# A change to a kernel

A Trainium2 kernel in Tile. Each change is traced through the code before it is run; then its result is given, and at the end why.

## The inputs

From the reference program:

~~~python
D_MODEL = 1024
BATCH = 1
SEQ = 2048
DEPTH = 2
GRID_W = 64
CTX_LEN = 256
N_MIXERS = 2
RMS_EPS = 1e-6
RW_HEAD = 64
RW_WIDTH = D_MODEL
RW_HEADS = RW_WIDTH // RW_HEAD
W_LORA = 64
A_LORA = 64
RW_IN_COLS = 4 * RW_WIDTH + 2 * (W_LORA + A_LORA)
RW_MIX_COLS = 3 * RW_WIDTH + 2 * (W_LORA + A_LORA)
GN_EPS = 64e-5
DA_HEADS = 8
DA_HEAD = 64
DA_VHEAD = 2 * DA_HEAD
DA_QW = DA_HEADS * 2 * DA_HEAD
DA_VW = DA_HEADS * DA_VHEAD
DA_GW = DA_VW
DA_IN_COLS = 2 * DA_QW + DA_VW + DA_GW
SUBLN_EPS = 1e-5
ROPE_THETA = 10000.0
ROPE_FREQS = DA_HEAD // 4
Q_BLOCK = 128
N_A = (DEPTH + 1) // 2
N_B = DEPTH // 2
kernel_name = "hybrid_rwkv7_diffattn_prefix_flow_block"
_drawn_inputs = setup_inputs
def setup_inputs(seed: int = 0) -> dict:
    key = jax.random.key(seed)
    ks = jax.random.split(key, 26)
    f32 = jnp.float32
    nrm = lambda k, shape, s: jax.random.normal(k, shape, f32) * s
    D = D_MODEL
    return {
        "x": nrm(ks[0], (BATCH, SEQ, D), 1.0),
        "c": nrm(ks[1], (BATCH, D), 1.0),
        "ctx": nrm(ks[2], (BATCH, CTX_LEN, D), 1.0),
        "c_ctx": nrm(ks[3], (D,), 1.0),
        "ada_w": nrm(ks[4], (DEPTH, D, 3 * D), 0.5 * D ** -0.5),
        "ada_b": nrm(ks[5], (DEPTH, 3 * D), 0.02),
        "norm_g": 1.0 + nrm(ks[6], (DEPTH, D), 0.02),
        "rw_in": nrm(ks[7], (N_A, D, RW_IN_COLS), D ** -0.5),
        "rw_mu": jax.random.uniform(ks[8], (N_A, RW_MIX_COLS), f32),
        "rw_w0": jax.random.uniform(ks[9], (N_A, 2, RW_WIDTH), f32, minval=-6.0, maxval=-1.0),
        "rw_w2": nrm(ks[10], (N_A, 2, W_LORA, RW_WIDTH), 0.1 * W_LORA ** -0.5),
        "rw_a0": nrm(ks[11], (N_A, 2, RW_WIDTH), 0.1),
        "rw_a2": nrm(ks[12], (N_A, 2, A_LORA, RW_WIDTH), 0.1 * A_LORA ** -0.5),
        "rw_kk": 0.85 + nrm(ks[13], (N_A, RW_WIDTH), 0.05),
        "rw_ka": 1.0 + nrm(ks[14], (N_A, RW_WIDTH), 0.05),
        "rw_rk": nrm(ks[15], (N_A, RW_HEADS, RW_HEAD), 0.1),
        "rw_gn_g": 1.0 + nrm(ks[16], (N_A, RW_WIDTH), 0.02),
        "rw_gn_b": nrm(ks[17], (N_A, RW_WIDTH), 0.02),
        "rw_out": nrm(ks[18], (N_A, RW_WIDTH, D), RW_WIDTH ** -0.5),
        "da_in": nrm(ks[19], (N_B, D, DA_IN_COLS), D ** -0.5),
        "da_qn": 1.0 + nrm(ks[20], (N_B, DA_HEAD), 0.02),
        "da_kn": 1.0 + nrm(ks[21], (N_B, DA_HEAD), 0.02),
        "da_lam": nrm(ks[22], (N_B, 4, DA_HEAD), 0.1),
        "da_subln": 1.0 + nrm(ks[23], (N_B, DA_VHEAD), 0.02),
        "da_out": nrm(ks[24], (N_B, DA_VW, D), DA_VW ** -0.5),
    }
def setup_inputs(seed=0):
    import zlib
    import numpy as np
    out = dict(_drawn_inputs(seed))
    spreads = {}
    factors = {'norm_g': 6.375,
     'rw_w2': 63.92,
     'rw_a0': 7.344,
     'rw_a2': 7.547,
     'rw_gn_g': 64.0,
     'rw_gn_b': 64.0,
     'da_qn': 56.609,
     'da_kn': 64.0,
     'da_lam': 8.0,
     'da_subln': 64.0,
     'rw_kk': 8.0}
    for name, (base, spread) in spreads.items():
        noise = np.random.default_rng([zlib.crc32(name.encode()), seed]).standard_normal(out[name].shape)
        drawn = base * np.exp(spread * noise) if base else spread * noise
        out[name] = jnp.asarray(drawn.astype(out[name].dtype))
    for name, factor in factors.items():
        out[name] = (out[name] * factor).astype(out[name].dtype)
    return out
~~~

## The kernel

This version passes the check below. Parts that the changes do not touch are left out, as marked.

~~~python
import itertools
import math
from contextlib import ExitStack, contextmanager
import numpy as np
import concourse.bass as bass
import concourse.tile as tile
from concourse import mybir
from concourse.masks import make_identity
F32 = mybir.dt.float32
F32R = mybir.dt.float32r
I32 = mybir.dt.int32
AF = mybir.ActivationFunctionType
ALU = mybir.AluOpType
AX = mybir.AxisListType
PSUM = bass.MemoryType.PSUM
DRAM = bass.MemoryType.DRAM
D = 1024
NCTX = 256
NLAT = 2048
T = NCTX + NLAT
KT = 8
CH = 64
NCH = T // CH
NPAIR = 8
HALF_DECAY = 0.5 * math.exp(-0.5)
LAM_INIT = 0.8 - 0.6 * math.exp(-0.3)
RSQRT_SEED = float(0x5F3759DF)
def bcast(ap, dim, n):
    ap = ap.unsqueeze(dim)
    shape = list(ap.shape)
    shape[dim] = n
    return ap.broadcast_to(shape)
# ... lines 33 to 35 left out
def in_order(k, *engines):
# ... lines 37 to 40 left out
    for ins in k.nc.cur_bb.bb.instructions[start:]:
        if ins.engine in engines:
            if ins.engine in last:
                k.tc.add_manual_dep(
# ... lines 45 to 48 left out
def rsqrt_steps(k, pool, s, n, tag, out=None, spread=None):
    nc = k.nc
    p = s.shape[0]
    y = pool.tile([p, n], F32, name=f"{tag}_y")
    t = pool.tile([p, n], F32, name=f"{tag}_t")
    nc.vector.tensor_scalar(y.bitcast(I32), s.bitcast(I32), -0.5, RSQRT_SEED, op0=ALU.mult, op1=ALU.add)
    for it in range(3):
        nc.vector.tensor_tensor(t, y, y, op=ALU.mult)
        nc.vector.scalar_tensor_tensor(t, t, -0.5, s, op0=ALU.mult, op1=ALU.mult)
        if it == 2 and out is not None:
            nc.vector.scalar_tensor_tensor(
                out, bcast(t, 2, spread), 1.5, bcast(y, 2, spread), op0=ALU.add, op1=ALU.mult)
            y = out
        else:
            nc.vector.scalar_tensor_tensor(y, t, 1.5, y, op0=ALU.add, op1=ALU.mult)
        yield y
def rsqrt(*args, **kwargs):
    for y in rsqrt_steps(*args, **kwargs):
        pass
    return y
def split_evac(k, dst_h, dst_l, ps):
    k.nc.scalar.copy(dst_h, ps)
    k.nc.vector.tensor_tensor(dst_l, ps, dst_h.bitcast(F32), op=ALU.subtract)
VEC_A = [("ada_b", 0, 24), ("ada_b", 1, 24), ("norm_g", 0, 8), ("norm_g", 1, 8), ("rw_mu", 0, 26),
         ("rw_w0", 0, 16), ("rw_a0", 0, 16)]
VEC_B = [("rw_kk", 0, 8), ("rw_ka", 0, 8), ("rw_rk", 0, 8), ("rw_gn_g", 0, 8), ("rw_gn_b", 0, 8),
         ("c", 0, 8), ("c_ctx", None, 8), ("da_subln", 0, 1)]
def setup(k, st):
    nc, tc, I = k.nc, k.tc, k.I
    con = st.enter_context(tc.tile_pool(name="con", bufs=1))
    k.con = con
    ident = con.tile([128, 128], F32, name="ident")
    make_identity(nc, ident)
    k.ident = ident
    with tc.tile_pool(name="p0", bufs=1) as p0, tc.tile_pool(name="p0w", bufs=3) as p0w, \
            tc.tile_pool(name="p0ps", bufs=2, space=PSUM) as pps:
        vecs = []
        for tag, lst in (("va", VEC_A), ("vb", VEC_B)):
            rows = p0.tile([128, 128], F32, name=f"rows_{tag}")
# ... lines 88 to 97 left out
            ps = pps.tile([128, 512], F32, name="ps")
            nc.tensor.transpose(ps[:, :128], rows, ident)
            v = con.tile([128, 128], F32, name=tag)
# ... lines 101 to 106 left out
        cv = con.tile([128, KT, 2], F32, name="cv")
        k.cv = cv
        th = p0.tile([128, KT], F32, name="th")
# ... lines 110 to 113 left out
    k.mod = [con.tile([128, 24, 2], F32, name=f"mod{layer}") for layer in range(2)]
# ... lines 115 to 133 left out
    cs = slice(4 * lo, 4 * hi)
# ... lines 135 to 140 left out
def gate_rows(k, layer, which, pool, psum, name):
    nc = k.nc
    ones = pool.tile([128, 128], F32, name="ones")
    nc.vector.memset(ones, 1.0)
    out = pool.tile([128, D], F32, name=name)
    for half in range(2):
        ps = psum()
        for j in range(4):
            dg = pool.tile([128, 128], F32, name="dg", bufs=2)
# ... lines 150 to 154 left out
def norm_rows(k, pool, x, junk):
    nc = k.nc
    ss = pool.tile([128, 1], F32, name="nm_ss")
    nc.scalar.activation(junk.rearrange("p a b -> p (a b)"), x, AF.Square, accum_out=ss)
    nc.vector.tensor_scalar(ss, ss, 1.0 / D, 1e-6, op0=ALU.mult, op1=ALU.add)
    rs = rsqrt(k, pool, ss, 1, "nm")
    nc.vector.tensor_scalar(x, x, rs, None, op0=ALU.mult)
# ... lines 162 to 177 left out
GROUPS = (
# ... lines 179 to 181 left out
)
def src_rows(k, t0, n):
    if t0 < NCTX:
        return k.I["ctx"][0, t0:t0 + n, :]
    return k.I["x"][0, t0 - NCTX:t0 - NCTX + n, :]
def phase1(k):
    nc, tc, I, S = k.nc, k.tc, k.I, k.S
    vec = k.vec
    with ExitStack() as st:
        pool = lambda name, bufs, **kw: st.enter_context(tc.tile_pool(name=name, bufs=bufs, **kw))
# ... lines 192 to 198 left out
        def cvec(name, like):
            return c1.tile([128, like.shape[1]], F32, name=name)
        def derived(name, src, a, b):
            t = cvec(name, src)
            nc.vector.tensor_scalar(t, src, a, b, op0=ALU.mult, op1=ALU.add)
            return t
# ... lines 205 to 214 left out
        bd = c1.tile([128, 128], F32, name="bd")
# ... lines 216 to 218 left out
        bd2 = c1.tile([128, 2], F32, name="bd2")
# ... lines 220 to 222 left out
        smask = c1.tile([128, 13, 64], F32, name="smask")
# ... lines 224 to 227 left out
        for d in range(2):
            e = c1.tile([128, 12, 65], F32, name=f"E1_{d}")
            nc.vector.memset(e[:, :, 0:1] if d == 0 else e[:, :, 64:65], 1.0)
            E1s.append(e)
        bank = lambda pool, name: lambda: pool.tile([128, 512], F32, name=name)
        mmb, msb, uqb = bank(mm, "mmps"), bank(ms, "msps"), bank(uq, "uqps")
        v3 = lambda t: t.rearrange("p (a b) -> p a b", b=64)
        def prepare(i, pool, share):
            x = pool.tile([128, D], F32, name="x")
            nc.sync.dma_start(out=x, in_=src_rows(k, 128 * i, 128))
            h = pool.tile([128, KT, 128], F32, name="ht")
            norm_rows(k, pool, x, h)
            yield
            flip_mod(k, 0, 1 if 128 * i < NCTX else 0, mmb, x, h, share)
            if 128 * i + 127 >= GROUPS[1][1][0][1]:
                nc.sync.dma_start(out=S["ht"][:, :, 128 * i:128 * i + 128], in_=h)
            yield h
        hH = hp.tile([128, KT, 772], F32R, name="hH")
        hL = hp.tile([128, KT, 772], F32R, name="hL")
        with tc.tile_pool(name="p1a", bufs=3) as wa, tc.tile_pool(name="p1f", bufs=7) as xf:
            first = [prepare(i, xf, 4) for i in range(7)]
            acc = [uqb()]
            for j, _ in enumerate(modulation(k, 0, 0, 4, 4, lambda: wa.tile([128, 2048], F32, name="ada"), acc,
                                             lambda: wa.tile([2, 512], F32, name="modrow"), msb)):
# ... lines 252 to 263 left out
        sp = pool("p1s", 1)
        def load_group(g):
            ew, loads, zeros, segs = GROUPS[g]
            for kt in range(KT):
                raw = (xp.tile([128, D], F32, name="x") if kt % 2 == 0 else
                       xp.tile([128, KT, 128], F32, name="ht").rearrange("p a b -> p (a b)"))
                for c in zeros:
                    nc.gpsimd.memset(raw[:, c:c + 1], 0.0)
                for c, t, n in loads:
                    nc.sync.dma_start(out=raw[:, c:c + n], in_=S["ht"][:, kt, t:t + n])
                split_evac(k, hH[:, kt, :ew], hL[:, kt, :ew], raw[:, :ew])
# ... lines 275 to 277 left out
        def weights():
            for col in columns:
                wr = wp.tile([128, KT, 128], F32, name="wr", bufs=1)
                nc.sync.dma_start(out=wr, in_=I["rw_in"][0][:, col:col + 128].rearrange("(a p) c -> p a c", p=128))
                wH = wp.tile([128, KT, 128], F32R, name="wH")
                wL = wp.tile([128, KT, 128], F32R, name="wL")
                split_evac(k, wH, wL, wr)
                ready.append((col, wH, wL))
                return
        def project(col):
            at, wH, wL = ready.pop()
            assert at == col
            weights()
            acc = [mmb() for _ in blocks]
            for kt in range(KT):
                for wt, ht, last in ((wH, hH, False), (wH, hL, False), (wL, hH, True)):
                    for a, (b0, b1) in zip(acc, blocks):
                        nc.tensor.matmul(a[:, :b1 - b0], wt[:, kt, :], ht[:, kt, b0:b1],
                                         start=(kt == 0 and wt is wH and ht is hH), stop=(kt == KT - 1 and last))
            return acc
        def shifted(acc, mi, name, bufs=None):
            U = up.tile([128, 772], F32, name="U")
            for a, (b0, b1) in zip(acc, blocks):
                nc.scalar.copy(U[:, b0:b1], a[:, :b1 - b0])
            m = up.tile([128, 768], F32, name=name, bufs=bufs)
# ... lines 303 to 311 left out
        def streams(d, g, p, pc, thw, tha, kk, km, rm, uks):
# ... lines 313 to 320 left out
            E2 = up.tile([128, 12, 64], F32, name="E2", bufs=1)
            nc.scalar.activation(E2, c3, AF.Exp, scale=-1.0)
            nc.vector.tensor_copy(k.dec[:, d, 12 * g:12 * g + 12, p], E1[:, :, 64] if d == 0 else E1[:, :, 0])
            QR = up.tile([128, 12, 2, 64], F32, name="QR")
            BK = up.tile([128, 12, 2, 64], F32, name="BK")
            nc.vector.tensor_tensor(QR[:, :, d, :], v3(kk), excl, op=ALU.mult)
            nc.vector.tensor_tensor(QR[:, :, 1 - d, :], v3(rm), incl, op=ALU.mult)
            uk = up.tile([128, 768], F32, name="uk")
# ... lines 329 to 339 left out
        def lora_weights(p):
            cs = slice(p * 128, (p + 1) * 128)
            w2 = wp.tile([128, 4, 128], F32, name="w2r", bufs=1)
            for j, (nm, d) in enumerate((("rw_w2", 0), ("rw_w2", 1), ("rw_a2", 0), ("rw_a2", 1))):
                for half in range(2):
                    nc.sync.dma_start(out=w2[half * 64:half * 64 + 64, j, :], in_=I[nm][0, d, :, cs])
            w2H = wp.tile([128, 4, 128], F32R, name="w2H", bufs=1)
            w2L = wp.tile([128, 4, 128], F32R, name="w2L", bufs=1)
            split_evac(k, w2H, w2L, w2)
            w2s.append((w2H, w2L))
        pending = iter(())
        for g in range(len(GROUPS)):
# ... lines 352 to 361 left out
            for j, nm in enumerate(("w", "a")):
# ... lines 363 to 368 left out
                for d in range(2):
                    s = sp.tile([128, 768], F32R, name=f"st_{nm}{d}")
# ... lines 371 to 374 left out
            def lora_out(d, j, w2H, w2L, p):
                nm, bias = (("w", hw0), ("a", ha0))[j]
                dst = up.tile([128, 768], F32, name=f"th{nm}", bufs=2)
                for b in range(2):
                    ps = uqb()
                    bs = slice(384 * b, 384 * b + 384)
                    for h, wt in enumerate((w2H, w2L)):
                        nc.tensor.matmul(ps[:, :384], wt[:, 2 * j + d, :], lora[(nm, d)][:, bs],
                                         start=(h == 0), stop=(h == 1))
                    nc.scalar.activation(dst[:, bs], ps[:, :384], AF.Tanh, scale=0.5,
                                         bias=bias[:, d * 8 + p:d * 8 + p + 1])
                return dst
            for p in range(NPAIR):
# ... lines 388 to 391 left out
                sq = up.tile([128, 768], F32, name="kt", bufs=1)
# ... lines 393 to 404 left out
                ss = up.tile([128, 12], F32, name="ss")
                nc.vector.tensor_scalar(ss, ps[:, :12], 1e-12, None, op0=ALU.add)
                rsb = up.tile([128, 12, 64], F32, name="kt", bufs=1)
# ... lines 408 to 411 left out
                kk = up.tile([128, 768], F32, name="kk", bufs=1)
# ... lines 413 to 424 left out
                sg = up.tile([128, 772], F32, name="sg", bufs=1)
# ... lines 426 to 429 left out
                if p % 2 == 0:
                    vtok = up.tile([128, 6, 2, 2, 64], F32, name="vtok", bufs=1)
# ... lines 432 to 448 left out
                streams(1, g, p, pc, thw[1], tha[1], kk, km, rm, uks)
                def bonus(p, pc, uks, rm, vm, sg, gs, segs):
                    nc.vector.tensor_tensor(uks[0], uks[0], uks[1], op=ALU.add)
                    nc.vector.scalar_tensor_tensor(uks[0], rm, rkv[:, pc], uks[0], op0=ALU.mult, op1=ALU.mult)
# ... lines 453 to 472 left out
ORDER = (list(range(NCH)), list(range(NCTX // CH - 1, -1, -1)) + list(range(NCH - 1, NCTX // CH - 1, -1)))
def causal_masks(k, pool):
    nc = k.nc
    mk = pool.tile([128, 2, 2, 64], F32, name="causal")
# ... lines 477 to 486 left out
def phase2(k):
    nc, tc, S = k.nc, k.tc, k.S
    ident = k.ident
    LO, HI = slice(0, 64), slice(64, 128)
    LEAD = 9
    with ExitStack() as st:
        pool = lambda name, bufs, **kw: st.enter_context(tc.tile_pool(name=name, bufs=bufs, **kw))
# ... lines 494 to 502 left out
        Xs = [c2.tile([128, 16, 64], F32, name=f"X{d}") for d in range(2)]
        U = c2.tile([128, 32, 64], F32, name="U")
        Tt = c2.tile([128, 32, 32], F32, name="Tt")
        Dg = c2.tile([128, 32, 32], F32, name="Dg")
# ... lines 507 to 511 left out
        ring = lambda name, n: [c2.tile(wide, F32, name=f"{name}{i}") for i in range(n)]
        LAs, LBs, BAs, BBs = ring("LA", LEAD + 1), ring("LB", LEAD + 1), ring("BA", 2), ring("BB", 2)
        def load(s):
            d, n = s % 2, ORDER[s % 2][s // 2]
            LA, LB = LAs[s % (LEAD + 1)], LBs[s % (LEAD + 1)]
            BA, BB = BAs[s % 2], BBs[s % 2]
            for t, nm, rows in ((BA, "bk", LO), (LA, "qr", LO), (BB, "bk", HI), (LB, "qr", HI)):
                nc.sync.dma_start(out=t[rows], in_=S[nm][d, n, rows])
            return LA, LB, BA, BB
        def scores(d, par, loaded, A32, E, Pb):
            LA, LB, BA, BB = loaded
            yield LA, LB, Pb
            br, kr = brow[d], krow[d]
            for ab in range(2):
                L, B = ((LA, BA), (LB, BB))[ab]
                for q in range(2):
                    ps = sc.tile([128, 4, 2, 64], F32, name="scps")
# ... lines 529 to 545 left out
        def invert(A32):
            N = ip.tile([128, 32, 32], F32, name="N", bufs=2)
            nc.vector.transpose(N[LO], A32[LO])
            nc.vector.transpose(N[HI].rearrange(ji), A32[HI])
            nc.gpsimd.affine_select(out=N, in_=N, pattern=[[1, 32], [-1, 32]], base=-1, channel_multiplier=0,
                                    compare_op=ALU.is_ge, fill=0.0)
            for m in range(1, 31):
                t = ip.tile([128, 31 - m, m], F32, name="rank1")
                nc.gpsimd.tensor_tensor(t, bcast(N[:, m + 1:32, m], 2, m), bcast(N[:, m, 0:m], 1, 31 - m), op=ALU.mult)
                nc.gpsimd.tensor_tensor(N[:, m + 1:32, 0:m], N[:, m + 1:32, 0:m], t, op=ALU.subtract)
            nc.gpsimd.memset(N.rearrange("p i j -> p (i j)")[:, 0:1024:33], -1.0)
            return N
        def unpack(N):
            lanes = lambda g: slice(32 * g, 32 * g + 32)
            nc.vector.transpose(Tt[lanes(0)].rearrange(ji), N[lanes(0)].rearrange(ji))
            yield
            nc.vector.transpose(Tt[lanes(3)].rearrange(ji), N[lanes(3)])
            yield
            nc.vector.transpose(Dg[LO].rearrange(ji), N[LO])
            yield
            nc.vector.transpose(Dg[HI].rearrange(ji), N[HI].rearrange(ji))
            yield
        parts = ((slice(0, 32), slice(32, 64), slice(32, 64)), (slice(96, 128), slice(64, 96), slice(0, 32)))
        def join_rows(E, par):
            cs = slice(16 * par, 16 * par + 16)
            ps = ch.tile([128, 16, 32], F32, name="chps")
            for h in range(16):
                c = 16 * par + h
                for e, m, uc in parts:
                    nc.tensor.matmul(ps[m, h], E[e, c], Tt[e, c], start=(h == 0), stop=True, skip_group_check=True)
            for e, m, uc in parts:
                nc.scalar.copy(Tt[m, cs], ps[m])
        def join(par):
# ... lines 579 to 584 left out
            ps = ch.tile([128, 16, 32], F32, name="chps")
# ... lines 586 to 592 left out
        def load_keys(q):
            d, n = q % 2, ORDER[q % 2][q // 2]
            t = kp.tile(wide, F32, name="BK")
            nc.sync.dma_start(out=t, in_=S["bk"][d, n])
            return t
        def new_rx(i, d):
            RX = rp.tile([128, 16, 64], F32, name="RX")
            n = ORDER[d][i]
            rows = S["v"][64 * n:64 * n + 64].rearrange("t (h v) -> t h v", v=64)
            nc.sync.dma_start(out=RX[HI, 0:8], in_=rows[:, 0:8])
            nc.sync.dma_start(out=RX[LO, 8:16], in_=rows[:, 8:16])
            return RX
        def turned(BK, KB):
            for q in range(2):
                ps = sc.tile([128, 4, 128], F32, name="scps")
                for j in range(4):
                    nc.tensor.transpose(ps[:, j], f2(BK[:, 4 * q + j]), ident)
                nc.scalar.copy(KB[:, 4 * q:4 * q + 4], ps.rearrange("p j (a c) -> p j a c", a=2))
                yield
        def chain(i, d, par, prep, KB):
# ... lines 613 to 617 left out
            RS = rs.tile([128, 16, 64], F32, name="RS")
# ... lines 619 to 623 left out
            for ab in range(2):
                ps = xo.tile([128, 8, 64], F32, name="xops")
                px.append(ps)
                L = (LA, LB)[ab]
# ... lines 628 to 633 left out
            pa = ch.tile([128, 8, 64], F32, name="chps")
# ... lines 635 to 642 left out
            pS = ch.tile([128, 8, 64], F32, name="chps")
# ... lines 644 to 673 left out
        RX = []
# ... lines 675 to 687 left out
        def spare():
            name, pool = next(turn)
            return pool.tile([128, D], F32, name=name)
        def modulations(parts, space, pool, name):
            bank = lambda: pool.tile([128, 512], F32, name=name)
            for layer, lo, hi in parts:
                yield from modulation(k, layer, lo, hi, 2, space, {lo // 4: bank()}, lambda: space()[0:2, :512], bank)
# ... lines 695 to 700 left out
        with in_order(k, mybir.EngineType.PE, mybir.EngineType.DVE, mybir.EngineType.Activation, mybir.EngineType.Pool):
            for q in range(-LEAD, nq):
# ... lines 703 to 706 left out
                if q >= 0:
                    KB = kp.tile(wide, F32, name="KB")
# ... lines 709 to 722 left out
                if s < nq:
                    if s % 4 == 0:
                        tiles[s // 4] = [ip.tile([128, 32, 32], F32, name="A32", bufs=1),
                                         ip.tile([128, 32, 32], F32, name="E", bufs=2), None]
                    A32, E, _ = tiles[s // 4]
                    if s % 2 == 0:
                        Pb = pb.tile([128, 16, 64], F32, name="Pb")
# ... lines 730 to 739 left out
def split_weights(k, raw_pool, dst_h, dst_l, src, kts=4):
    n = src.shape[1]
    for k0 in range(0, KT, kts):
        raw = raw_pool.tile([128, kts, n], F32, name="wraw")
        k.nc.sync.dma_start(out=raw, in_=src[k0 * 128:(k0 + kts) * 128].rearrange("(a p) c -> p a c", p=128))
        split_evac(k, dst_h[:, k0:k0 + kts], dst_l[:, k0:k0 + kts], raw)
def matmul_split(k, ps, sH, sL, mH, mL, kts=KT):
    for kt in range(kts):
        for s, m, last in ((sH, mH, False), (sH, mL, False), (sL, mH, True)):
            k.nc.tensor.matmul(ps, s(kt), m(kt), start=(kt == 0 and s is sH and m is mH),
                               stop=(kt == kts - 1 and last))
def readout(k):
    nc, tc, S = k.nc, k.tc, k.S
    with ExitStack() as st:
        pool = lambda name, bufs, **kw: st.enter_context(tc.tile_pool(name=name, bufs=bufs, **kw))
# ... lines 755 to 757 left out
        sp = pool("p3s", 2)
        mm = pool("p3mm", 4, space=PSUM)
        tp = pool("p3t", 4, space=PSUM)
        mmb = lambda: mm.tile([128, 512], F32, name="mmps")
        tpb = lambda: tp.tile([128, 512], F32, name="tps")
        flat = lambda t: t.rearrange("p a b -> p (a b)")
        ab = lambda t: t.rearrange("p (a b) v -> p a b v", a=2)
        wH = wp.tile([128, KT, D], F32R, name="woH")
        wL = wp.tile([128, KT, D], F32R, name="woL")
        def rows(i, first):
            ts = slice(128 * i, 128 * i + 128)
            of = xp.tile([128, 16, 64], F32, name="of")
            ob = xp.tile([128, 16, 64], F32, name="ob")
            sgg = xp.tile([128, NPAIR, 128], F32, name="sgg")
            bv = xp.tile([128, NPAIR, 128], F32, name="bv")
# ... lines 773 to 779 left out
            mean = sp.tile([128, 16], F32, name="mean")
# ... lines 781 to 784 left out
            var = sp.tile([128, 16], F32, name="var")
# ... lines 786 to 799 left out
            yH = xp.tile([128, NPAIR, 128], F32R, name="yH")
            yL = xp.tile([128, NPAIR, 128], F32R, name="yL")
            split_evac(k, yH, yL, sgg)
            yield yH, yL
        def product(i, yH, yL):
            which = 1 if 128 * i < NCTX else 0
            x = xp.tile([128, D], F32, name="x", bufs=3)
            nc.sync.dma_start(out=x, in_=src_rows(k, 128 * i, 128))
            for half in range(2):
# ... lines 809 to 812 left out
                t = sp.tile([128, 512], F32, name="gated")
# ... lines 814 to 817 left out
            h = xp.tile([128, KT, 128], F32, name="ht")
# ... lines 819 to 823 left out
        N = T // 128
# ... lines 825 to 827 left out
        def fetch(q):
            raws[q] = [k.raw.tile([128, 4, 256], F32, name="wraw") for _ in range(2)]
            for j, raw in enumerate(raws[q]):
                nc.sync.dma_start(out=raw, in_=k.I["rw_out"][0][512 * j:512 * j + 512, 256 * q:256 * q + 256]
                                  .rearrange("(a p) c -> p a c", p=128))
        def split(q):
            for j, raw in enumerate(raws.pop(q)):
                at = slice(4 * j, 4 * j + 4), slice(256 * q, 256 * q + 256)
                split_evac(k, wH[:, *at], wL[:, *at], raw)
# ... lines 837 to 860 left out
def in_weights(k, pool, n):
    wH = pool.tile([128, KT, 256], F32R, name="wH")
    wL = pool.tile([128, KT, 256], F32R, name="wL")
    cs = slice(256 * (n % 16), 256 * (n % 16) + 256)
    split_weights(k, k.raw, wH, wL, k.I["da_in"][0][:, cs])
    return wH, wL
def in_rows(k, t0):
    raw = k.raw.tile([128, KT, 128], F32, name="hraw")
    k.nc.sync.dma_start(out=raw, in_=k.S["ht"][:, :, t0:t0 + 128])
    return raw
GRP = 1152
GT = GRP // 128
def rope_tables():
    rows = np.repeat(np.arange(NLAT // 64), 64).astype(np.float32)
    cols = np.tile(np.arange(64), NLAT // 64).astype(np.float32)
    inv = (np.float32(10000.0) ** (-np.arange(16, dtype=np.float32) / np.float32(16))).astype(np.float32)
    ang = np.stack([rows[:, None] * inv, cols[:, None] * inv], axis=1)[:, :, None, :]
    out = np.zeros((2, T, 2, 2, 16), np.float32)
    out[0, :NCTX] = 1.0
    out[0, NCTX:] = np.cos(ang)
    out[1, NCTX:] = np.sin(ang) * np.array([1.0, -1.0], np.float32)[:, None]
    return out.reshape(2, T, 64)
def project1(k):
    nc, tc, I, S = k.nc, k.tc, k.I, k.S
    with ExitStack() as st:
        pool = lambda name, bufs, **kw: st.enter_context(tc.tile_pool(name=name, bufs=bufs, **kw))
# ... lines 887 to 893 left out
        for j, nm in enumerate(("da_qn", "da_kn")):
            g = cp.tile([128, 64], F32, name=nm)
# ... lines 896 to 899 left out
        sub = cp.tile([128, 128], F32, name="subln")
        nc.sync.dma_start(out=sub, in_=I["da_subln"].broadcast_to([128, 128]))
        nc.vector.tensor_scalar(sub, sub, 0.5 * (1.0 - LAM_INIT), None, op0=ALU.mult)
        hH = hp.tile([128, KT, GRP], F32R, name="hH")
        hL = hp.tile([128, KT, GRP], F32R, name="hL")
        ready, count = k.ahead, itertools.count(len(k.ahead))
        def weights():
            n = next(count)
            if n < 16 * T // GRP:
                ready.append(in_weights(k, wp if n // 2 % 2 else k.early, n))
        def store(c, t0, out):
            kind = "qqkkvvgg"[c]
            r0 = t0 - NCTX if kind in "qg" else t0
            nc.sync.dma_start(out=S[{"q": "q", "k": "k", "v": "v1", "g": "sg1"}[kind]]
                              [r0:r0 + 128, 512 * (c % 2):512 * (c % 2) + 512], in_=out)
        def normed(c, g, tab, pair):
            n = len(pair)
            sqs = []
            ss = ep.tile([128, 2, 8], F32, name="ss", bufs=2)
            for j, (i, ps) in enumerate(pair):
                sq = ep.tile([128, 8, 64], F32, name="sq")
                nc.scalar.activation(sq.rearrange("p a b -> p (a b)"), ps, AF.Square)
                nc.vector.tensor_reduce(ss[:, j], sq, axis=AX.X, op=ALU.add)
                sqs.append(sq)
            s2 = ss.rearrange("p a b -> p (a b)")[:, :8 * n]
            nc.vector.tensor_scalar(s2, s2, 1.0 / 64, 1e-6, op0=ALU.mult, op1=ALU.add)
            rs = rsqrt(k, ep, s2, 8 * n, f"qk{n}")
            tb = tab[0 if c < 2 else 1]
            ys = []
            for j, (i, ps) in enumerate(pair):
                y = ep.tile([128, 512], F32, name="out")
                y3 = y.rearrange("p (a b) -> p a b", b=64)
                nc.vector.tensor_tensor(y3, ps.rearrange("p (a b) -> p a b", b=64),
                                        bcast(rs[:, 8 * j:8 * j + 8], 2, 64), op=ALU.mult)
                nc.gpsimd.tensor_tensor(sqs[j], y3, bcast(tb[:, 1, i], 1, 8), op=ALU.mult)
                ys.append((y, y3))
            for j, (i, ps) in enumerate(pair):
                nc.vector.tensor_tensor(ys[j][1], ys[j][1], bcast(tb[:, 0, i], 1, 8), op=ALU.mult)
            half2 = lambda t: t.rearrange("p a (b h f) -> p (a b) h f", b=2, h=2)
            for j, (i, ps) in enumerate(pair):
                nc.vector.tensor_tensor(half2(ys[j][1]), half2(ys[j][1]), half2(sqs[j])[:, :, ::-1, :], op=ALU.add)
                store(c, GRP * g + 128 * i, ys[j][0])
        def rotation(g):
            rope = rp.tile([128, 2, GT, 64], F32, name="rope")
            for r in range(2):
                nc.sync.dma_start(out=rope[:, r],
                                  in_=I["rope"][r, GRP * g:GRP * g + GRP].rearrange("(i p) e -> p i e", p=128))
            tab = [rp.tile([128, 2, GT, 64], F32, name=f"tab{j}") for j in range(2)]
            for j in range(2):
                nc.vector.tensor_tensor(tab[j].rearrange("p r i e -> p (r i) e"), rope.rearrange("p r i e -> p (r i) e"),
                                        bcast(gains[j], 1, 2 * GT), op=ALU.mult)
            return tab
        for g in range(T // GRP):
            for c in range(8):
                kind = "qqkkvvgg"[c]
                ws, ready[:] = list(ready), []
                pair = []
                skip = NCTX // 128 if g == 0 else 0
                for at, i in enumerate((*range(skip, GT), *range(skip))):
                    t0 = GRP * g + 128 * i
                    ts = slice(128 * i, 128 * i + 128)
                    if c == 0:
                        raw = k.rows.pop(0) if k.rows else in_rows(k, t0)
                        split_evac(k, hH[:, :, ts], hL[:, :, ts], raw)
                    if c == 0 and at == 1:
                        tab = rotation(g)
                    if at in (GT // 3, 2 * GT // 3):
                        weights()
                    if t0 < NCTX and kind in "qg":
                        continue
                    ps = mm.tile([128, 512], F32, name="mmps")
                    for half, (wH, wL) in enumerate(ws):
                        matmul_split(k, ps[:, 256 * half:256 * half + 256], lambda kt: hH[:, kt, ts],
                                     lambda kt: hL[:, kt, ts], lambda kt: wH[:, kt], lambda kt: wL[:, kt])
                    if kind in "qk":
                        pair.append((i, ps))
# ... lines 976 to 979 left out
                    out = ep.tile([128, 512], F32, name="out")
                    if kind == "v":
                        nc.scalar.copy(out, ps)
                    else:
                        nc.scalar.activation(out, ps, AF.Tanh, scale=0.5)
                        nc.vector.scalar_tensor_tensor(out, out, 1.0, ps, op0=ALU.add, op1=ALU.mult)
                        v = out.rearrange("p (a b) -> p a b", b=128)
                        nc.gpsimd.tensor_tensor(v, v, bcast(sub, 1, 4), op=ALU.mult)
                    store(c, t0, out)
                if pair:
                    normed(c, g, tab, pair)
KTL = T // 128
QTL = NLAT // 128
BANKS = tuple((b, min(b + 512, T)) for b in range(0, T, 512))
CUT = (0, 768, 1536, T)
def attention(k):
    nc, tc, I, S = k.nc, k.tc, k.I, k.S
    with ExitStack() as st:
        pool = lambda name, bufs, **kw: st.enter_context(tc.tile_pool(name=name, bufs=bufs, **kw))
# ... lines 999 to 1004 left out
        op = pool("p5o", 2)
        sp = pool("p5s", 4)
        sc = pool("p5sc", 1, space=PSUM)
        tp = pool("p5t", 2, space=PSUM)
        pv = pool("p5v", 1, space=PSUM)
        lv = cp.tile([128, 4, 64], F32, name="lv")
        nc.sync.dma_start(out=lv.rearrange("p a b -> p (a b)"),
                          in_=I["da_lam"].rearrange("o a b -> o (a b)").broadcast_to([128, 256]))
        ls = cp.tile([128, 2], F32, name="ls")
# ... lines 1014 to 1016 left out
        neglam = cp.tile([128, 1], F32, name="neglam")
        nc.vector.scalar_tensor_tensor(neglam, ls[:, 1:2], -LAM_INIT, ls[:, 0:1], op0=ALU.add, op1=ALU.subtract)
        one = cp.tile([128, 1], F32, name="one")
        nc.vector.memset(one, 1.0)
        heads = {}
        def load_head(h):
            hs = slice(128 * h, 128 * h + 128)
            H = heads[h] = Ctx()
            tile3 = lambda ap: ap[:, hs].rearrange("(j p) e -> p j e", p=128)
            H.kraw = rp.tile([128, KTL, 128], F32, name="kraw", bufs=1)
            nc.sync.dma_start(out=H.kraw, in_=tile3(S["k"]))
            H.q = rp.tile([128, QTL, 128], F32, name="qraw")
            nc.sync.dma_start(out=H.q, in_=tile3(S["q"]))
            H.v = kp.tile([128, KTL, 128], F32, name="v")
            nc.sync.dma_start(out=H.v, in_=tile3(S["v1"]))
            H.sg = rp.tile([128, QTL, 128], F32, name="sg")
            nc.sync.dma_start(out=H.sg, in_=tile3(S["sg1"]))
            H.ks = [kp.tile([128, T], F32R, name=f"ks{c}") for c in range(2)]
            H.o = op.tile([128, QTL, 128], F32, name="o")
            H.ss = op.tile([128, QTL], F32, name="ss")
            H.z0 = op.tile([128, QTL], F32, name="z0")
        def doubled(src, name, bufs):
            t = sp.tile([128, src.shape[1], 2, 64], F32, name=name, bufs=bufs)
            nc.gpsimd.tensor_tensor(t, bcast(src, 2, 2), one.unsqueeze(2).unsqueeze(3).broadcast_to(list(t.shape)), op=ALU.mult)
            return t
        def flip(ps, t):
            for j in range(t.shape[1]):
                nc.tensor.transpose(ps[:, 128 * j:128 * j + 128], t[:, j].rearrange("p a b -> p (a b)"), k.ident)
        def keys(h):
            H = heads[h]
            for c in range(2):
                for b0, b1 in BANKS:
                    k2 = doubled(H.kraw[:, b0 // 128:b1 // 128, 64 * c:64 * c + 64], "k2", 2)
                    yield
                    ps = tp.tile([128, 512], F32, name="tps")
# ... lines 1052 to 1058 left out
        def query(n):
            h, t = divmod(n, QTL)
            q2 = doubled(heads[h].q[:, t].rearrange("p (a b) -> p a b", b=64), "q2", 2)
            yield
            ps = tp.tile([128, 512], F32, name="tps")
            flip(ps, q2)
            yield
            qt = qp.tile([128, 256], F32, name="qt")
            qh = qp.tile([128, 256], F32R, name="qh")
            ql = qp.tile([128, 256], F32R, name="ql")
            nc.scalar.copy(qh, ps[:, :256])
            nc.scalar.copy(qt, ps[:, :256])
            nc.gpsimd.tensor_tensor(ql, qt, qh.bitcast(F32), op=ALU.subtract)
            queries[n] = qh, ql
            yield
        tiles = {}
        def scores(n, c, between):
            h, t = divmod(n, QTL)
            qh, ql = queries[n]
            cs = slice(128 * c, 128 * c + 128)
            mx = sp.tile([128, 5], F32, name=f"mx{c}")
            ps = []
            for b, (b0, b1) in enumerate(BANKS):
                s = sc.tile([128, 512], F32, name=f"sc{b}")
                ps.append(s)
                ks = heads[h].ks[c][:, b0:b1]
                nc.tensor.matmul(s[:, :b1 - b0], qh[:, cs], ks, start=True, stop=False)
                nc.tensor.matmul(s[:, :b1 - b0], ql[:, cs], ks, start=False, stop=True)
                nc.vector.tensor_reduce(mx[:, b:b + 1], s[:, :b1 - b0], axis=AX.X, op=ALU.max)
                if b in between:
                    between[b]()
            m = sp.tile([128, 1], F32, name=f"m{c}")
            nc.vector.tensor_reduce(m, mx, axis=AX.X, op=ALU.max, negate=True)
            return ps, m
        def exponentials(n, c, ps, m):
            if c == 0:
                tiles[n] = [pp.tile([128, T], F32, name="p0", bufs=3), pp.tile([128, T], F32, name="p1")]
            z = sp.tile([128, 5], F32, name=f"z{c}")
            for b, (b0, b1) in enumerate(BANKS):
                nc.scalar.activation(tiles[n][c][:, b0:b1], ps[b][:, :b1 - b0], AF.Exp, bias=m,
                                     accum_out=z[:, b:b + 1])
            return z
        def combine(n, z0, z1):
            h, t = divmod(n, QTL)
            zs = heads[h].z0[:, t:t + 1]
            r = sp.tile([128, 1], F32, name="r")
            nc.vector.tensor_reduce(r, z1, axis=AX.X, op=ALU.add)
            nc.vector.tensor_reduce(zs, z0, axis=AX.X, op=ALU.add)
            nc.vector.reciprocal(r, r)
            nc.vector.scalar_tensor_tensor(r, r, neglam, zs, op0=ALU.mult, op1=ALU.mult)
            P0, P1 = tiles[n]
            for b0, b1 in zip(CUT, CUT[1:]):
                nc.vector.tensor_scalar(P1[:, b0:b1], P1[:, b0:b1], r, None, op0=ALU.mult)
                nc.gpsimd.tensor_tensor(P0[:, b0:b1], P0[:, b0:b1], P1[:, b0:b1], op=ALU.add)
                yield
        def values(n):
            h, t = divmod(n, QTL)
            H = heads[h]
            P0 = tiles.pop(n)[0]
            acc = pv.tile([128, 128], F32, name="pv")
            at = {}
            def transpose(b, eng):
                b0, b1 = BANKS[b]
                ps = tp.tile([128, 512], F32, name="tps")
                for c in range(b0, b1, 128):
                    nc.tensor.transpose(ps[:, c - b0:c - b0 + 128], P0[:, c:c + 128], k.ident)
                at[b] = ap.tile([128, 512], F32, name="at", bufs=4)
                (eng.copy if eng is nc.scalar else eng.tensor_copy)(at[b][:, :b1 - b0], ps[:, :b1 - b0])
            def product(b):
                b0, b1 = BANKS[b]
                for c in range(b0, b1, 128):
                    nc.tensor.matmul(acc, at[b][:, c - b0:c - b0 + 128], H.v[:, c // 128], start=(c == 0),
                                     stop=(c == T - 128))
            def close():
                nc.vector.tensor_copy(H.o[:, t], acc)
            def square():
                sq = sp.tile([128, 128], F32, name="sq", bufs=1)
                nc.scalar.activation(sq, H.o[:, t], AF.Square, accum_out=H.ss[:, t:t + 1])
            return transpose, product, close, square
        def readout1(h):
            H = heads[h]
            rz = sp.tile([128, QTL], F32, name="rz")
            nc.vector.reciprocal(rz, H.z0)
            nc.vector.tensor_tensor(H.ss, H.ss, rz, op=ALU.mult)
            nc.vector.tensor_tensor(H.ss, H.ss, rz, op=ALU.mult)
            nc.vector.tensor_scalar(H.ss, H.ss, 1.0 / 128, 1e-5, op0=ALU.mult, op1=ALU.add)
            yield
            for y in rsqrt_steps(k, sp, H.ss, QTL, "sub"):
                yield
            nc.vector.tensor_tensor(y, y, rz, op=ALU.mult)
            for t0 in range(0, QTL, 4):
                t4 = slice(t0, t0 + 4)
                nc.gpsimd.tensor_tensor(H.o[:, t4], H.o[:, t4], H.sg[:, t4], op=ALU.mult)
                nc.gpsimd.tensor_tensor(H.o[:, t4], H.o[:, t4], bcast(y[:, t4], 2, 128), op=ALU.mult)
                yield
            nc.sync.dma_start(out=S["y"][:, 128 * h:128 * h + 128].rearrange("(j p) e -> p j e", p=128), in_=H.o)
            del heads[h]
        nh = getattr(k, "nheads", 8)
        N = nh * QTL
        load_head(0)
        for _ in keys(0):
            pass
        qs = [query(n) for n in range(N)]
        for _ in qs[0]:
            pass
        for _ in qs[1]:
            pass
        zs = {}
        none = iter(())
        kgen, rgen, square = none, none, None
        skip = lambda *a: None
        with in_order(k, mybir.EngineType.PE, mybir.EngineType.DVE, mybir.EngineType.Activation, mybir.EngineType.Pool):
            for n in range(N + 2):
                h, t = divmod(n, QTL)
                if t == 2 and h + 1 < nh:
                    load_head(h + 1)
                    kgen = keys(h + 1)
# ... lines 1176 to 1179 left out
                if n < N:
                    s0 = scores(n, 0, between)
                else:
                    between[2]()
                    between[3]()
# ... lines 1185 to 1187 left out
                if n < N:
                    z0 = exponentials(n, 0, *s0)
                if n + 2 < N:
                    next(qs[n + 2])
                joint = combine(n - 1, *zs.pop(n - 1)) if 1 <= n <= N else none
                next(joint, None)
                transpose(2, nc.vector)
                next(joint, None)
                product(1)
                if n < N:
                    s1 = scores(n, 1, {})
                if t >= 5:
                    next(kgen, None)
                transpose(3, nc.scalar)
                product(2)
# ... lines 1203 to 1205 left out
                if n + 2 < N:
                    next(qs[n + 2])
                if n < N:
                    zs[n] = z0, exponentials(n, 1, *s1)
                if n + 2 < N:
                    next(qs[n + 2])
                close()
                next(joint, None)
                if t >= 4:
                    next(kgen, None)
                next(rgen, None)
                if n >= 2 and (n - 1) % QTL == 0:
                    square()
                    square = None
                    rgen = readout1((n - 2) // QTL)
            for _ in rgen:
                pass
def finish(k):
    nc, tc, S = k.nc, k.tc, k.S
    with ExitStack() as st:
        pool = lambda name, bufs, **kw: st.enter_context(tc.tile_pool(name=name, bufs=bufs, **kw))
        wp = pool("p6w", 1)
        wr = pool("p6r", 2)
        mp = pool("p6m", 1)
        xp = pool("p6x", 3)
        sp = pool("p6s", 2)
        mm = pool("p6mm", 4, space=PSUM)
        tp = pool("p6t", 3, space=PSUM)
        wH = wp.tile([128, KT, D], F32R, name="woH")
        wL = wp.tile([128, KT, D], F32R, name="woL")
        for q in range(4):
            cs = slice(256 * q, 256 * q + 256)
            split_weights(k, wr, wH[:, :, cs], wL[:, :, cs], k.I["da_out"][0][:, cs])
        gate = gate_rows(k, 1, 0, mp, lambda: mm.tile([128, 512], F32, name="mmps"), "gate")
        for i in range(QTL):
            ts = slice(128 * i, 128 * i + 128)
            y = xp.tile([128, D], F32, name="y")
            x = xp.tile([128, D], F32, name="x")
            nc.sync.dma_start(out=y, in_=S["y"][ts])
            nc.sync.dma_start(out=x, in_=S["x1"][ts])
            yH = xp.tile([128, KT, 128], F32R, name="yH")
            yL = xp.tile([128, KT, 128], F32R, name="yL")
            for half in range(2):
                hs = slice(4 * half, 4 * half + 4)
                ps = tp.tile([128, 4, 128], F32, name="tps")
                for j in range(4):
                    kt = 4 * half + j
                    nc.tensor.transpose(ps[:, j], y[:, kt * 128:(kt + 1) * 128], k.ident)
                split_evac(k, yH[:, hs], yL[:, hs], ps)
            for half in range(2):
                cs = slice(512 * half, 512 * half + 512)
                ps = mm.tile([128, 512], F32, name="mmps")
                matmul_split(k, ps, lambda kt: yH[:, kt], lambda kt: yL[:, kt],
                             lambda kt: wH[:, kt, cs], lambda kt: wL[:, kt, cs])
                t = sp.tile([128, 512], F32, name="gated")
                nc.vector.tensor_tensor(t, ps, gate[:, cs], op=ALU.mult)
                nc.vector.tensor_tensor(x[:, cs], x[:, cs], t, op=ALU.add)
            nc.sync.dma_start(out=k.out[ts], in_=x)
SCRATCH = {
    "ht": [128, KT, T],
# ... lines 1266 to 1278 left out
def block(tc, ins, out):
    with ExitStack() as st:
        k = Ctx()
        k.nc, k.tc, k.I, k.out = tc.nc, tc, ins, out
        dram = st.enter_context(tc.tile_pool(name="scratch", bufs=1, space=DRAM))
        k.S = {name: dram.tile(shape, F32, name=f"s_{name}") for name, shape in SCRATCH.items()}
        setup(k, st)
        k.dec = k.con.tile([128, 2, NCH, NPAIR], F32, name="dec")
        phase1(k)
        phase2(k)
        with tc.tile_pool(name="early", bufs=2) as k.early, tc.tile_pool(name="raw", bufs=2) as k.raw:
# ... lines 1290 to 1294 left out
NAMES = ["x", "c", "ctx", "c_ctx", "ada_w", "ada_b", "norm_g", "rw_in", "rw_mu", "rw_w0", "rw_w2", "rw_a0", "rw_a2",
         "rw_kk", "rw_ka", "rw_rk", "rw_gn_g", "rw_gn_b", "rw_out", "da_in", "da_qn", "da_kn", "da_lam", "da_subln",
         "da_out"]
def kernel(**inputs):
# ... lines 1299 to 1303 left out
    ins = {name: nc.dram_tensor(f"in_{name}_dram", arrays[f"in_{name}_dram"].shape, F32, kind="ExternalInput").ap()
           for name in NAMES + ["rope"]}
    out = nc.dram_tensor("out_0_dram", (1, NLAT, D), F32, kind="ExternalOutput").ap()
# ... lines 1307 to 1311 left out
~~~

## The check

Each version is built for the chip and then run in the instruction-level simulator with its race detector on. The run must end, and the outputs must be finite and agree with the reference within bounds. A version can fail by a data race, a semaphore race, a deadlock, NaN or inf, wrong values, a read of memory that it has not written, or a refusal by the build. The simulator fills memory that was never written with NaN and refuses most reads of bytes that still belong to an earlier tile. Tile gives a tile its slot at its first write; tiles of one tag take their slots in the order in which the code first writes them, while other ready work may be reordered; a deadlock over slots is found when the kernel is built.

## Change 1, to the kernel above

~~~diff
--- before.py
+++ after.py
@@ -1135,24 +1135,28 @@
                 sq = sp.tile([128, 128], F32, name="sq", bufs=1)
                 nc.scalar.activation(sq, H.o[:, t], AF.Square, accum_out=H.ss[:, t:t + 1])
             return transpose, product, close, square
-        def readout1(h):
+        def readout1(h, t0, t1):
             H = heads[h]
-            rz = sp.tile([128, QTL], F32, name="rz")
-            nc.vector.reciprocal(rz, H.z0)
-            nc.vector.tensor_tensor(H.ss, H.ss, rz, op=ALU.mult)
-            nc.vector.tensor_tensor(H.ss, H.ss, rz, op=ALU.mult)
-            nc.vector.tensor_scalar(H.ss, H.ss, 1.0 / 128, 1e-5, op0=ALU.mult, op1=ALU.add)
-            yield
-            for y in rsqrt_steps(k, sp, H.ss, QTL, "sub"):
+            ts = slice(t0, t1)
+            n = t1 - t0
+            rz = sp.tile([128, n], F32, name=f"rz{n}")
+            nc.vector.reciprocal(rz, H.z0[:, ts])
+            ss = sp.tile([128, n], F32, name=f"rss{n}")
+            nc.vector.tensor_tensor(ss, H.ss[:, ts], rz, op=ALU.mult)
+            nc.vector.tensor_tensor(ss, ss, rz, op=ALU.mult)
+            nc.vector.tensor_scalar(ss, ss, 1.0 / 128, 1e-5, op0=ALU.mult, op1=ALU.add)
+            yield
+            for y in rsqrt_steps(k, sp, ss, n, f"sub{n}"):
                 yield
             nc.vector.tensor_tensor(y, y, rz, op=ALU.mult)
-            for t0 in range(0, QTL, 4):
-                t4 = slice(t0, t0 + 4)
-                nc.gpsimd.tensor_tensor(H.o[:, t4], H.o[:, t4], H.sg[:, t4], op=ALU.mult)
-                nc.gpsimd.tensor_tensor(H.o[:, t4], H.o[:, t4], bcast(y[:, t4], 2, 128), op=ALU.mult)
+            for c in range(t0, t1, 4 if t0 == 0 else 2):
+                cs = slice(c, c + (4 if t0 == 0 else 2))
+                eng = nc.gpsimd if c % 4 == 0 else nc.vector
+                eng.tensor_tensor(H.o[:, cs], H.o[:, cs], H.sg[:, cs], op=ALU.mult)
+                eng.tensor_tensor(H.o[:, cs], H.o[:, cs], bcast(y[:, cs.start - t0:cs.stop - t0], 2, 128), op=ALU.mult)
                 yield
-            nc.sync.dma_start(out=S["y"][:, 128 * h:128 * h + 128].rearrange("(j p) e -> p j e", p=128), in_=H.o)
-            del heads[h]
+            nc.sync.dma_start(out=S["y"][128 * t0:128 * t1, 128 * h:128 * h + 128].rearrange("(j p) e -> p j e", p=128),
+                              in_=H.o[:, ts])
         nh = getattr(k, "nheads", 8)
         N = nh * QTL
         load_head(0)
@@ -1163,6 +1167,8 @@
             pass
         for _ in qs[1]:
             pass
+        ends = {QTL * h + QTL - 1: (0, QTL) for h in range(nh - 1)}
+        ends.update({N - 5: (0, QTL - 4), N - 1: (QTL - 4, QTL)})
         zs = {}
         none = iter(())
         kgen, rgen, square = none, none, None
@@ -1214,10 +1220,10 @@
                 if t >= 4:
                     next(kgen, None)
                 next(rgen, None)
-                if n >= 2 and (n - 1) % QTL == 0:
+                if n - 2 in ends:
                     square()
                     square = None
-                    rgen = readout1((n - 2) // QTL)
+                    rgen = readout1((n - 2) // QTL, *ends[n - 2])
             for _ in rgen:
                 pass
 def finish(k):
~~~

### Trace

1. The diff, hunk by hunk.
 - `readout1(h, t0, t1)` now works on a range of tiles. It adds tags `rz{n}`, `rss{n}`, `sub{n}_y` and `sub{n}_t` in `sp` (4 slots each), no longer writes `H.ss`, chooses Pool or DVE per chunk, stores only rows `128*t0:128*t1`, and drops `del heads[h]`.
 - `ends` is a new map from tile number to range.
 - The condition at the foot of the loop becomes `n - 2 in ends`, and `rgen` is made from `ends[n - 2]`.

2. What does `ends` hold? Without an override of `nheads`, nh = 8, QTL = 16 and N = 128. The comprehension gives 15, 31, 47, 63, 79, 95, 111, each with (0, 16). The update adds 123: (0, 12) and 127: (12, 16). The ranges for head 7 are disjoint and cover 0..15, so as a table it is complete.

3. Are heads 0 to 6 started at the same trips as before? The old condition held at n = 17, 33, ..., 113, 129. The new one holds at n = 17, 33, ..., 113, then 125 and 129. The head index (n - 2) // 16 is 0 at 17, 6 at 113, 7 at 125 and 7 at 129. The indices are right.

4. Are the inputs of the first piece of head 7 complete at n = 125? `close()` precedes the condition in the same trip and copies `acc` to `H.o[:, t]`. The functions from `values` belong to tile n - 2 by the old use at n = 17 (the exact assignment is in left out lines). `square()` then writes the `H.ss` column of tile 123, which is t = 11. `combine(n - 1, ...)` has already written `H.z0` for tile 124, column 12. Columns 0 to 11 of `H.z0` and `H.ss` are therefore written by the time `readout1(7, 0, 12)` reads `[:, 0:12]`. This closes on those column slices.

5. Can `square = None` in the middle of a head disturb the next trip? The old code also set it to None at n = 17 and continued with n = 18, so the left out code accepts None there. Where it is tested and assigned again is left out. No fault is shown.

6. Shapes and engines of the new body. For (0, 12), n = 12: `rz`, `ss`, `y` and `t` are [128, 12], and `rsqrt_steps` takes n = 12 for its own tiles. The names carry the width, so a 12-wide and a 4-wide tile do not share a tag. Each is written whole before it is read: `rz` by `reciprocal`, `ss` by the first multiply, `y` by the seed instruction, `t` by `tensor_tensor(t, y, y)`.
 Chunks for (0, 12) are c = 0, 4, 8, all with c % 4 == 0, so all on Pool. Chunks for (12, 16) are c = 12 on Pool and c = 14 on DVE. The slice of `y` at c = 14 is 2:4, inside width 4. All operands are in SBUF, so the ban on GpSimd access to PSUM is not touched. Dependencies between Pool and DVE on `H.o` go through tile tracking.

7. Does dropping `del heads[h]` keep a slot occupied? It only removed a dictionary entry. Slots of `op` and `rp` turn over by tag at the next first write, after the recorded accesses. Head 7 needs its entry for both pieces, made at 125 and 129, and it is still present. The new small tags add at most 16 fp32 per partition each; the growth is small and the total cannot be formed.

8. How many times must each generator be advanced? For (0, 16): one yield after the scaling, three from `rsqrt_steps`, four after the chunks, then the advance that issues the DMA. That is 1 + 3 + 4 + 1 = 9. For head 6 it is made at n = 113. The printed `next(rgen, None)` stands before the condition, so advances are at n = 114 to 122. It is finished before 125, so replacing `rgen` there loses nothing.

9. The same count for (0, 12): 1 + 3 + 3 + 1 = 8 advances. It is made at n = 125, and `range(N + 2)` ends with n = 129.
 - n = 126: `reciprocal`, the `ss` multiplies and scaling, first yield.
 - n = 127: seed and iteration 0 of the rsqrt.
 - n = 128: iteration 1.
 - n = 129: iteration 2, suspended at the yield inside `for y in rsqrt_steps(...)`.
 The multiply `y * rz`, the three chunks and the DMA have not been emitted.

10. What follows in trip 129? After that fourth advance, `n - 2` is 127, which is in `ends`, and `rgen = readout1(7, 12, 16)` replaces the suspended generator. Nothing printed keeps the old one. The drain `for _ in rgen: pass` runs only the (12, 16) generator, which stores rows 1536:2048 for columns 896:1024. Rows 0:1536 of those columns are never stored.

11. Could another line advance `rgen`? The only printed advance is the one counted. Lines 1176 to 1179, 1185 to 1187 and 1203 to 1205 of the loop are left out. Four further advances in trips 126 to 129 would be needed. No printed line indicates them.

12. Is another writer of these rows visible? The store in `readout1` is the only printed write of `S["y"]`. Before the change, one generator made at n = 129 was wholly drained, so the whole column block was stored. The change divides it in two and finishes only the second.

13. Who reads the missing bytes? In `finish`, trip i = 0 runs `nc.sync.dma_start(out=y, in_=S["y"][ts])` for rows 0:128 and all 1024 columns. Columns 896:1024 hold never written DRAM scratch. Then kt = 7 in half 1 transposes `y[:, 896:1024]` into PSUM, and `split_evac` and the matmuls spread it over the whole output row. The same holds for i = 0 to 11; i = 12 to 15 find written rows. The NaN fill would be a sign of the same read.

14. Other kinds of failure. The abandoned generator leaves only complete DVE instructions on its own tiles, and no wait is left without its increment, because tile makes the semaphores from emitted instructions. No deadlock follows. No new PSUM access exists.

15. Weighing. Steps 2 to 8 close. Steps 9 to 13 give a fault independent of the schedule, since it lies in which instructions are emitted: four advances where eight are needed. The forecast is that `finish` reads rows of `S["y"]` for head 7 that no instruction wrote, with NaN in the output as its consequence. The doubt is in left out loop lines that might advance `rgen`, and in whether the check names the read or the NaN first.

Verdict before the run: it reads memory that it has not written, or goes out of bounds (chance of passing: 9 in 100).

### Result

The version produced NaN or inf.

~~~text
NonfiniteError: s_y_69 has 16384 nan elements, 12.5%
~~~

## Trying a fix

Steps 9, 10 and 13 found this fault. The 16384 NaN elements of `s_y_69` are 128 rows by head 7's 128 columns, 12.5% of one 128 by 1024 read in `finish`. The suspended generator must be drained before `rgen` is replaced; the final drain covers only its successor.

~~~diff
--- before.py
+++ after.py
@@ -1224,4 +1224,6 @@
                     square()
                     square = None
+                    for _ in rgen:
+                        pass
                     rgen = readout1((n - 2) // QTL, *ends[n - 2])
             for _ in rgen:
~~~

At n = 129 the drain emits the multiply by `rz`, three Pool chunks and the store of rows 0:1536; the last loop then stores 1536:2048. At earlier replacements `rgen` is empty or finished, so nothing else moves. No tile or tag is added, and both pieces touch separate columns of `H.o`. A second fault in the never executed (0, 12) tail is possible, but its slices and shapes agree, so a pass is expected. Chance of passing: 93 in 100.

The patched version passed the check.

The run confirms that the (0, 12) generator was dropped unfinished and that draining it at the reassignment cures the fault; the patched version was not run on a chip. Both pieces and their ranges stay. Given up is the spread of the first piece's tail over further steps: what is left after four advances is emitted at once at n = 129, ahead of the second piece. A second `next(rgen, None)` in trips 126 to 129 would also supply the eight advances; no run tested it.

## Why change 1 failed

The rule is Python's: code after a yield runs only if the generator is advanced. It comes from the code. Before the change, each head's generator but the last had 16 trips for its nine advances, and the last was made at n = 129 and drained after the loop. A chip would be harmed: rows 0:1536 of head 7's columns would hold stale scratch and spoil outputs (not run).

The trace in hindsight. The cause was right, but the outcome was not named as the check names it: step 15 put the unwritten read first, "with NaN in the output as its consequence", while the result is reported as NaN, in `s_y_69` itself. Steps 9 and 10 decided it. The NaN in `s_y_69` and the pass of the patched version together settle the doubts of steps 11 and 12: no left-out line supplied the missing advances or another store. Step 7 is false in "add at most 16 fp32 per partition each": `sp` has 4 slots, so a 16-wide tag takes 64 fp32. The net growth is 4 × (16 + 32 + 32) = 320 fp32, or 1280 bytes before padding, for `rz`, `rss` and the two `sub` tags in turn. Steps 4 and 5 rested partly on left-out lines. No second fault was named, and none showed.

To carry over. When a change alters how long a stepped generator is or when its variable is reassigned, as a split into pieces does, count the advances each generator needs against those it gets before the reassignment; where they fall short, look for a drain before it.
